# A change to a kernel

A Trainium2 kernel in Tile. Each change is traced through the code before it is run; then its result is given, and at the end why.

## The inputs

From the reference program:

~~~python
D_MODEL = 1024
BATCH = 1
SEQ = 256
DEPTH = 1
GRID_W = 64
CTX_LEN = 256
GLA_HEADS = 4
GLA_DK = 64
GLA_DV = 128
GLA_WIDTH = GLA_HEADS * GLA_DV
GATE_RANK = 16
GATE_NORMALIZER = 16.0
CHUNK = 64
POOL_WINDOWS = (2, 4, 8, 16)
POOL_GROUP = 128
POOL_WIDTH = POOL_GROUP * len(POOL_WINDOWS)
MIX_WIDTH = GLA_WIDTH + POOL_WIDTH
Q_COLS = GLA_HEADS * GLA_DK
K_COLS = GLA_HEADS * GLA_DK
V_COLS = GLA_WIDTH
G_COLS = GLA_WIDTH
A_COLS = 2 * GATE_RANK
P_COLS = POOL_WIDTH
OFF_K = Q_COLS
OFF_V = OFF_K + K_COLS
OFF_G = OFF_V + V_COLS
OFF_A = OFF_G + G_COLS
OFF_P = OFF_A + A_COLS
IN_COLS = OFF_P + P_COLS
N_GROUPS = 4
EXPERTS_PER_GROUP = 8
N_EXPERTS = N_GROUPS * EXPERTS_PER_GROUP
TOP_K_INNER = 2
D_EXPERT = 256
EPS = 1e-6
Q_BLOCK = 128
ROPE_THETA = 10000.0
GN_EPS = 1e-5
NEG_BIG = -1e30
A_HEADS = 8
A_HEAD_DIM = 64
IDX_HEADS = 8
IDX_DIM = 64
TOPK_MAX = 256
A_WIDTH = A_HEADS * A_HEAD_DIM
R_HEADS = 4
R_QK_DIM = 128
R_V_DIM = 256
R_WIDTH = R_HEADS * R_V_DIM
D_FF = 2816
def setup_inputs(seed=0):
    out = dict(first_inputs(seed))
    for name, value in second_inputs(seed + 1).items():
        if name != "x":
            out[name + "_2"] = value
    return out
def setup_inputs(seed=0):
    import zlib
    import numpy as np
    out = dict(_drawn_inputs(seed))
    spreads = {}
    factors = {'gla_norm_g': 2.784,
     'pool_scale': 3.337,
     'ffn1_norm_2': 4.737,
     'mix_norm_2': 2.789,
     'ret_gn_2': 6.997,
     'ffn2_norm_2': 5.49,
     'ple_norm_2': 8.0}
    for name, (base, spread) in spreads.items():
        noise = np.random.default_rng([zlib.crc32(name.encode()), seed]).standard_normal(out[name].shape)
        drawn = base * np.exp(spread * noise) if base else spread * noise
        out[name] = __import__('jax').numpy.asarray(drawn.astype(out[name].dtype))
    for name, factor in factors.items():
        out[name] = (out[name] * factor).astype(out[name].dtype)
    return out
~~~

## The kernel

This version passes the check below. Parts that the changes do not touch are left out, as marked.

~~~python
from contextlib import ExitStack, contextmanager
import numpy as np
import concourse.bass as bass
import concourse.tile as tile
from concourse import mybir
from concourse._compat import with_exitstack
F32 = mybir.dt.float32
F32R = mybir.dt.float32r
I32 = mybir.dt.int32
BF16 = mybir.dt.bfloat16
AF = mybir.ActivationFunctionType
ALU = mybir.AluOpType
AX = mybir.AxisListType
PSUM = bass.MemoryType.PSUM
P = 128
D = 1024
KD = 8
NE = 32
NU = 11
CAP = 32
NEG = -1e30
GONE = -3e38
TWO_PI_A = 6.28125
TWO_PI_B = float(np.float32(2 * np.pi - 6.28125))
TWO_PI_C = float(2 * np.pi - 6.28125 - float(np.float32(2 * np.pi - 6.28125)))
PI_SAFE = 3.1415925
def shape_constants():
    k = np.arange(P)[:, None]
    m = np.arange(P)[None, :]
    same = (k // 64) == (m // 64)
    blocks = [
# ... lines 32 to 34 left out
        np.concatenate([k // 64 == m[:, 0:32], k // 64 == m[:, 0:32] - 2, np.tile(np.arange(1, 33)[None, :], (P, 1)),
# ... lines 36 to 42 left out
    ]
    cst = np.stack(blocks, 1).astype(np.float32).reshape(P, -1)
    def window(n, w):
        lo = w // 2
        hi = w - 1 - lo
        i = np.arange(n)
        a, b = np.clip(i - lo, 0, n), np.clip(i + hi + 1, 0, n)
        mat = (i[None, :] >= a[:, None]) & (i[None, :] < b[:, None])
        return mat / (b - a)[:, None]
# ... lines 52 to 71 left out
def body(ctx: ExitStack, tc: tile.TileContext, I, out, dbg=None):
    nc = tc.nc
    mm = nc.tensor.matmul
    V, S, G = nc.vector, nc.scalar, nc.gpsimd
    cp = ctx.enter_context(tc.tile_pool(name="cp", bufs=1))
    xp = ctx.enter_context(tc.tile_pool(name="xp", bufs=1))
    gp4 = ctx.enter_context(tc.tile_pool(name="gp4", bufs=10))
    gp2 = ctx.enter_context(tc.tile_pool(name="gp2", bufs=7))
    gp1 = ctx.enter_context(tc.tile_pool(name="gp1", bufs=6))
    sp = ctx.enter_context(tc.tile_pool(name="sp", bufs=2))
    psa = ctx.enter_context(tc.tile_pool(name="psa", bufs=4, space=PSUM))
    psb = ctx.enter_context(tc.tile_pool(name="psb", bufs=4, space=PSUM))
    ends = {"left": ctx.enter_context(ExitStack()), "right": ctx.enter_context(ExitStack())}
    kinds, turn_of = {}, {}
    SHAPES = {"g4": ([P, 1024], F32), "raw": ([P, 2048], F32), "hi": ([P, 1024], F32R), "lo": ([P, 1024], F32R), "mw": ([P, 3, 2 * D], F32)}
    def weight_pools(side, *pools):
        ends[side].close()
        for kind in SHAPES:
            kinds[kind] = [x for x in kinds.get(kind, []) if x[0] != side]
            turn_of[kind] = 0
        for kind, bufs in pools:
            name = f"{kind}{side[0]}{sum(x[0] == side for x in kinds[kind])}"
            pool = ends[side].enter_context(tc.tile_pool(name=name, bufs=bufs, side=side, reuse_waits="tile"))
            kinds[kind] += [(side, pool)] * bufs
    def weight(kind, name=None, dt=None):
        of = kinds[kind]
        pool = of[turn_of[kind] % len(of)][1]
        turn_of[kind] += 1
        shape, dt0 = SHAPES[kind]
        return pool.tile(shape, dt or dt0, tag=kind, name=name or kind)
    def t4x(name, dt=F32):
        return weight("g4", name, dt)
    weight_pools("left", ("raw", 3), ("hi", 4), ("lo", 4), ("g4", 4))
    weight_pools("right", ("raw", 2), ("hi", 2), ("lo", 2))
    def acc():
        return psa.tile([P, 512], F32, tag="acc", name="acc")
    def bank():
        return psb.tile([P, 512], F32, tag="mm", name="mm")
    def small(n, name, bufs=2, dt=F32):
        return sp.tile([P, n], dt, tag=name, name=name, bufs=bufs)
    def t4(name, dt=F32):
        return gp4.tile([P, 1024], dt, tag="g4", name=name)
    def t2(name, dt=F32):
        return gp2.tile([P, 512], dt, tag="g2", name=name)
    def t1(name, dt=F32):
        return gp1.tile([P, 256], dt, tag="g1", name=name)
    def blocks(name, n, dt=F32, x=0):
        tiles = [(t4x if i < x else t4)(f"{name}{i}", dt).rearrange("p (a b) -> p a b", b=256) for i in range((n + 3) // 4)]
        return [tiles[k // 4][:, k % 4, :] for k in range(n)], tiles
    def blocks2(name, n, x=0):
        tiles = [(t4x if i < x else t4)(f"{name}{i}", F32R).rearrange("p (a i b) -> p a i b", a=2, i=2) for i in range(n // 2)]
        return [tiles[k // 2][:, k % 2] for k in range(n)]
    def show(name, ap):
        if dbg is not None and name in dbg:
            nc.sync.dma_start(dbg[name], ap)
    def v2(ap):
        return ap.rearrange("p (a b) -> p a b", a=2)
    def v4(ap):
        return ap.rearrange("p (a b) -> p a b", a=4)
    def load(src, a, b):
        t = weight("raw")
        v = t[:, : a * b].rearrange("p (a b) -> p a b", a=a)
        asked[:] = [nc.sync.dma_start(v, src)]
        return v
# ... lines 136 to 138 left out
    def after(instructions):
        with ExitStack() as order:
            for i in instructions:
                order.enter_context(tc.issue_after(i.ins))
            yield
    def split(raw):
        a, b = raw.shape[1], raw.shape[2]
        hi = weight("hi")
        lo = weight("lo")
        h = hi[:, : a * b].rearrange("p (a b) -> p a b", a=a)
        l = lo[:, : a * b].rearrange("p (a b) -> p a b", a=a)
        with after(behind):
            split_act(h, l, raw)
        return h, l
    def kxn(w, k0, nk, c0, n):
        return load(w[k0 * P:(k0 + nk) * P, c0:c0 + n].rearrange("(k p) f -> p k f", p=P), nk, n)
    def split_act(hi, lo, src):
        S.copy(hi, src)
        return V.tensor_tensor(lo, src, hi.bitcast(F32), op=ALU.subtract)
    newton = []
    def rsqrt(ss, n, scale, eps, name, ss2=None):
# ... lines 160 to 162 left out
        if ss2 is not None:
            if eps:
                V.tensor_scalar(v, ss, ss2, eps / scale, op0=ALU.add, op1=ALU.add)
            else:
                V.tensor_tensor(v, ss, ss2, op=ALU.add)
        elif eps:
            V.tensor_scalar(v, ss, eps / scale, None, op0=ALU.add)
        else:
            v = ss
        bits = 0x5F3759DF - float(np.log2(-f0)) * 2.0 ** 23 - 2.0 ** 31
        V.tensor_scalar(z.bitcast(I32), v.bitcast(I32), -0.5, bits, op0=ALU.mult, op1=ALU.add)
        for f in (f0, f1):
            if n == 1:
                V.tensor_scalar(t, z, v, z, op0=ALU.mult, op1=ALU.mult)
            else:
                V.tensor_tensor(t, z, v, op=ALU.mult)
                V.tensor_tensor(t, t, z, op=ALU.mult)
            if f == f0:
                V.scalar_tensor_tensor(t, t, 10.0 / 3.0 / (f * f), t, op0=ALU.subtract, op1=ALU.mult)
                V.scalar_tensor_tensor(z, t, 5.0 / f ** 4, z, op0=ALU.add, op1=ALU.mult)
            else:
                newton[:] = [V.scalar_tensor_tensor(z, t, 3.0 / (f * f), z, op0=ALU.subtract, op1=ALU.mult)]
        return z
    def rms(xt):
        ss = small(2, "rmsss", 4)
        junk = gp2.tile([P, 1024], BF16, tag="g2", name="junk")
        for i in range(2):
            c = slice(i * 512, (i + 1) * 512)
            S.activation(junk[:, c], xt[:, c], AF.Square, accum_out=ss[:, i:i + 1])
        return rsqrt(ss[:, 0:1], 1, 1.0 / D, 1e-6, "rms", ss[:, 1:2])
    def row_bcast(dst, row, n):
        nc.sync.dma_start(dst, bass.AP(tensor=row.tensor, offset=row.offset, ap=[[0, P], [1, n]]))
        return dst
    cst = cp.tile([P, 4, P], F32, name="cst")
# ... lines 197 to 199 left out
    LF, LB, SF, SB, AFW = (tri[:, i * P:(i + 1) * P] for i in range(5))
# ... lines 201 to 207 left out
    g2T = cp.tile([P, KD], F32, name="g2T")
    nc.scalar.dma_start(g2T.rearrange("p (b k) -> p b k", k=4), I["norm2_g"][0].rearrange("(b p k) -> p b k", p=P, k=4))
    xres = xp.tile([P, 2, D], F32, name="xres")
    xT2 = xp.tile([P, KD, 2, 256], F32R, name="xT2")
    xTh, xTl = xT2[:, :, 0, :], xT2[:, :, 1, :]
    cstr = cp.tile([P, 3, P], F32R, name="cstr")
    identr, onesr, strictr = (cstr[:, i, :] for i in range(3))
    CI = cp.tile([P, 2, 32], F32R, name="CI")
    vT = cp.tile([P, 36], F32, name="vT")
    sT = cp.tile([P, KD, 32], F32, name="sT")
# ... lines 218 to 227 left out
    def tok_mm(pa, lhs, w, c0, n, starts, stops, kh, skip=(0, 0)):
        raw = kxn(w, 4 * kh, 4, c0, n)
        for k2 in range(2):
            hi, lo = split(raw[:, 2 * k2:2 * k2 + 2, :])
            for s, (h_, l_) in enumerate(lhs):
                for t in range(2):
                    c = slice(t * P, (t + 1) * P)
                    for kk in range(2):
                        k = 4 * kh + 2 * k2 + kk
                        o, z = pa[s][t][:, skip[s]:n], slice(skip[s], n)
                        mm(o, h_[k][:, c], hi[:, kk, z], start=k == starts, stop=False)
                        mm(o, l_[k][:, c], hi[:, kk, z], start=False, stop=False)
                        mm(o, h_[k][:, c], lo[:, kk, z], start=False, stop=k == stops)
    def tok_panel(lhs, w, c0, n, skip=(0, 0), between=None):
        pa = [(acc(), acc()) for _ in lhs]
        for kh in range(2):
            tok_mm(pa, lhs, w, c0, n, 0, KD - 1, kh, skip)
            if between:
                between()
        return pa
    def col_block(raw, x2, nk):
        hi, lo = split(raw)
        pb = bank()
        for k in range(nk):
            mm(pb, hi[:, k, :], x2[k], start=k == 0, stop=False, skip_group_check=True)
        for k in range(nk):
            mm(pb[:, 0:256], lo[:, k, :], x2[k][:, 0:256], start=False, stop=k == nk - 1, skip_group_check=True)
        return pb
    def halves(dst, pb):
        S.copy(dst, pb[:, 256:512])
        V.tensor_tensor(dst, dst, pb[:, 0:256], op=ALU.add)
    ended = []
    def down(w, nk, hh, hl, order=None, between=None):
        pa = [[acc() for _ in range(2)] for _ in range(2)]
        order = order or list(range(0, nk, 2))
        seq = [k + kk for k in order for kk in range(2)]
        def step(k, t, hi, lo, ns=(0, 1)):
            c = slice(t * P, (t + 1) * P)
            for n in ns:
                mm(pa[t][n], hh[k][:, c], hi[:, 0, n * 512:(n + 1) * 512], start=k == seq[0], stop=False)
            for n in ns:
                mm(pa[t][n], hl[k][:, c], hi[:, 0, n * 512:(n + 1) * 512], start=False, stop=False)
            for n in ns:
                last = mm(pa[t][n], hh[k][:, c], lo[:, 0, n * 512:(n + 1) * 512], start=False, stop=k == seq[-1])
            return last
        late = []
        for k0 in order:
            if between and k0 == order[len(order) // 2]:
                between()
            raw = kxn(w, k0, 2, 0, D)
            for kk in range(2):
                parts = split(raw[:, kk:kk + 1, :])
                step(k0 + kk, 0, *parts)
                if k0 + kk in seq[-4:]:
                    late.append((k0 + kk, parts))
                else:
                    step(k0 + kk, 1, *parts)
        for n in range(2):
            for k, parts in late:
                ended[:] = [step(k, 1, *parts, ns=(n,))]
        return pa
    def ffn_pair(wg, wu, c0, hh, hl, k0):
        rg, ru = kxn(wg, 0, 8, c0[0], 256), kxn(wu, 0, 8, c0[1], 256)
        for m in range(2):
            sg, su = t1("ffsg"), t1("ffsu")
            for dst, raw in ((sg, rg), (su, ru)):
                halves(dst, col_block(raw[:, :, m * P:(m + 1) * P], xT2_, KD))
            S.activation(sg, sg, AF.Silu)
            V.tensor_tensor(sg, sg, su, op=ALU.mult)
            split_act(hh[k0 + m], hl[k0 + m], sg)
    xTh_ = [xTh[:, k, :] for k in range(KD)]
    xTl_ = [xTl[:, k, :] for k in range(KD)]
    xT2_ = [xT2[:, k].rearrange("p i c -> p (i c)") for k in range(KD)]
    b12 = t2("b12")[:12, :]
    def ada_load(k, c0, nk, n):
        return kxn(I["w_ada"][0], k, nk, c0, n)
    w_ada0 = [kxn(I["w_ada"][0], k, 1, 0, 2048) for k in range(3)]
    nc.sync.dma_start(b12, I["b_ada"][0].rearrange("(j n) -> j n", n=512))
    cin = [t4x("cin"), t4x("cin")]
    for t in range(2):
        nc.sync.dma_start(cin[t], I["ctx"][0, t * P:(t + 1) * P, :])
        nc.sync.dma_start(xres[:, t, :], I["x"][0, t * P:(t + 1) * P, :])
    def ada_row(pa, w, k, nch):
        for j in range(nch):
            mm(pa[32 * j:32 * j + 32, :], sT[:, k, :], w[:, 512 * j:512 * j + 512], start=k == 0, stop=False)
    def ada_end(pa, j0, nch):
        for j in range(nch):
            sel = ident[:12, j0 + j:j0 + j + 1].to_broadcast([12, 32])
            mm(pa[32 * j:32 * j + 32, :], sel, b12, start=False, stop=True)
        row = t2("modrow")
        S.copy(row[:32 * nch, :], pa[:32 * nch, :])
        return row
    def ada_wide(j):
        part = t4x("ada")
        G.memset(part, 0.0)
        nc.sync.dma_start(part[0:1, :], I["b_ada"][0:1, j * D:(j + 1) * D])
        return part
    def ada_step(part, j, k2):
        w = load(I["w_ada"][0, 2 * k2 * P:(2 * k2 + 2) * P, j * D:(j + 1) * D].rearrange("(k p) f -> p k f", p=P), 2, D)
        for kk in range(2):
            V.scalar_tensor_tensor(part, w[:, kk, :], sT[:, 2 * k2 + kk, 0:1], part, op0=ALU.mult, op1=ALU.add)
    def spread(part, add=None, mul=None):
        for n in range(2):
            c = slice(n * 512, (n + 1) * 512)
            pb = bank()
            mm(pb, ones, part[:, c], start=True, stop=True)
            if mul is None:
                S.copy(part[:, c], pb)
            else:
                V.scalar_tensor_tensor(part[:, c], pb, add, mul[:, c], op0=ALU.add, op1=ALU.mult)
    wa = t1("wa").rearrange("p (k f) -> p k f", f=32)
    wd = t2("wd")[:65, :]
    V.memset(wd, 0.0)
    def norm_T(src, name):
        xn = [t4("xn"), t4("xn")]
        dst, tiles = blocks(name, KD)
        rr = [rms(src[t]) for t in range(2)]
        for t in range(2):
# ... lines 346 to 358 left out
    for k in range(KD):
        w = w_ada0.pop(0) if w_ada0 else kxn(I["w_ada"][0], k, 1, 0, 2048)
        ada_row(pa, w[:, 0, :], k, 4)
    row = ada_end(pa, 0, 4)
# ... lines 363 to 366 left out
    nc.sync.dma_start(wd[64:65, :], I["b_decay"][0:1].rearrange("o d k -> o (d k)"))
    tri0 = weight("raw")[:, 0:640]
    nc.sync.dma_start(tri0, I["cst"][:, 512:])
    V.tensor_copy(tri, tri0)
# ... lines 371 to 373 left out
    modT = cp.tile([P, 4, 4, 2], F32, name="modT")
    V.tensor_copy(modT, pt.rearrange("p (s j c) -> p j s c", s=4, c=32)[:, :, :, 0:2])
    modT = modT.rearrange("p j s v -> p (j s) v")
    gaT = cp.tile([P, KD, 2], F32, name="gaT")
    V.tensor_scalar(gaT, modT[:, 8:16, :], 1.0, None, op0=ALU.add)
    V.tensor_tensor(gaT, gaT, g1T[:, :, None].to_broadcast([P, KD, 2]), op=ALU.mult)
    cTh, cTht = blocks("cTh", KD, F32R)
    cTl, cTlt = blocks("cTl", KD, F32R)
    for src, tiles, v, hs, ls in ((cT, cTt, 1, cTht, cTlt),
                                  (xT, xTt, 0, [xTh[:, 0:4, :], xTh[:, 4:8, :]], [xTl[:, 0:4, :], xTl[:, 4:8, :]])):
# ... lines 384 to 393 left out
    def gate_load():
        return [kxn(I["w_ada"][0], 4 * (k2 % 2) + 2 * (k2 // 2), 2, 5 * D, D) for k2 in range(4)]
    grow = cp.tile([P, 512], F32, name="grow")
    def gate_moe(ws_):
# ... lines 398 to 409 left out
        S.copy(grow, pa)
    wah = weight("hi", "wah")[:, :512].rearrange("p (k f) -> p k f", k=KD)
    split_act(wah[:, :, 0:32], wah[:, :, 32:64], wa)
    aT = {}
    for s, (h_, l_) in (("c", cL), ("x", xL)):
        pb = bank()
        for k in range(KD):
            for w, x in ((wah, h_[k]), (wah[:, :, 0:32], l_[k]))[::1 if k == 0 else -1]:
                mm(pb[:w.shape[2], :256], w[:, k, :], x, start=k == 0 and x is h_[0], stop=k == KD - 1 and x is h_[k])
        t = t1("aT" + s)[:65, :]
# ... lines 420 to 444 left out
    def sums(o, terms):
        n = 2 * len(terms)
        for i, (mask, x, c) in enumerate((m, x, c) for m, both, c in terms for x in both):
            mm(o, mask, x[:, c], start=i == 0, stop=i == n - 1)
# ... lines 449 to 451 left out
    def ada_some(n=None):
        for _ in range(next(ada_share) if n is None else n):
            if steps:
                j, k2 = steps.pop(0)
                if k2 == 0:
                    wide[j] = ada_wide(j)
                ada_step(wide[j], j, k2)
# ... lines 459 to 473 left out
    F_, B_ = slice(0, 256), slice(256, 512)
    for t in range(2):
        pb = bank()
        if t == 0:
            sums(pb[:, F_], [(AFW, lac[0], F_), (onesr, lac[1], F_)])
            sums(pb[:, B_], [(strictr, lac[0], B_)])
        else:
            sums(pb[:, F_], [(AFW, lac[1], F_)])
            sums(pb[:, B_], [(strictr, lac[1], B_), (onesr, lac[0], B_)])
# ... lines 483 to 492 left out
    for d in range(2):
        n0 = 0 if d == 0 else 3
        V.tensor_copy(stt[d][:, n0], v2(pb[:, d * 256:(d + 1) * 256]))
    eb, enb, est = (t4(n).rearrange("p (t d c) -> p t d c", t=2, d=2) for n in ("eb", "enb", "est"))
    dec = cp.tile([P, 2, 2, 4], F32, name="dec")
# ... lines 498 to 530 left out
    for d in range(2):
        for n in ((0, 1, 2) if d == 0 else (3, 2, 1)):
            r = slice((n % 2) * 64, (n % 2) * 64 + 64)
            pb = bank()
            for h in range(4):
                mm(pb[(h % 2) * 64:(h % 2) * 64 + 64, (h // 2) * P:(h // 2 + 1) * P],
                   est[r, n // 2, d, h * 64:(h + 1) * 64], v_[r, n // 2, h * P:(h + 1) * P],
                   start=True, stop=True)
            nn = n + 1 if d == 0 else n - 1
            for p2 in range(2):
                V.scalar_tensor_tensor(stt[d][:, nn, p2], stt[d][:, n, p2], dec[:, d, p2, n:n + 1],
                                       pb[:, p2 * P:(p2 + 1) * P], op0=ALU.mult, op1=ALU.add)
    sc = [[None, None], [None, None]]
    for t in range(2):
# ... lines 545 to 557 left out
        V.tensor_tensor(sc[t][0], sc[t][0], sc[t][1], op=ALU.add)
    catT, catt = blocks("catT", KD)
    cah, caht = blocks("cah", KD, F32R)
    cal, calt = blocks("cal", KD, F32R)
    pp = tok_panel((xL,), w_in, 1568, 512, (0, 0), ada_some)
    p_ = v2(t4("p_"))
# ... lines 564 to 586 left out
    def unit_load(src, e, pieces=1):
        t = weight("mw")
        n = 2 * D // pieces
        for c in range(0, 2 * D, n):
            nc.sync.dma_start(t[:, :len(e), c:c + n], src[:, :, c:c + n])
        return t
    def unit_loads(u, some=3):
        e = experts[u]
        a, b = e[0], e[-1] + 1
        for h in range(2):
            if h < some and (u, h) not in wi:
                wi[u, h] = unit_load(I["w_expert_in"][0, a:b, 512 * h:512 * h + 512, :].rearrange(
                    "e (p k) f -> p e (k f)", k=4), e, 4 if u == NU - 1 and h == 1 else 1)
        if some > 2 and u not in wo:
            wo[u] = unit_load(I["w_expert_out"][0, a:b].rearrange("e (p k) f -> p e (k f)", k=2), e)
    def channels(k):
        return slice(512 * (k // 4) + k % 4, 512 * (k // 4) + 512, 4)
# ... lines 604 to 640 left out
    for t in range(2):
# ... lines 642 to 655 left out
        orr.append(rsqrt(ss, 4, 1.0 / P, 1e-6, "orm"))
    weight_pools("right")
    prjw = ctx.enter_context(tc.tile_pool(name="prj", bufs=1, side="right", reuse_waits="tile")).tile(
        [P, 2, D], F32, tag="prj", name="prj")
    weight_pools("right", ("mw", 1))
    nc.sync.dma_start(prjw, I["w_ple_proj_2"][0].rearrange("(k p) f -> p k f", p=P))
    pin = v2(t2("pin"))
    nc.sync.dma_start(pin, I["p_2"][0, 0].rearrange("(t p) d -> p t d", p=P))
    pg = tok_panel((xL,), w_in, 1024, 512, (0, 0), ada_some)
    def ahead():
        columns()
        with after(asked):
            unit_loads(0, 1)
# ... lines 669 to 691 left out
    def embed(t, n):
        pprj[t, n] = acc()
        for k in range(2):
            mm(pprj[t, n], pinT[:, k, t * P:(t + 1) * P], prjw[:, k, n * 512:(n + 1) * 512], start=k == 0, stop=k == 1)
# ... lines 696 to 715 left out
    def logits(t):
        pl = bank()
        for k in range(KD):
            last = mm(pl[:, 0:40], x1T[t][:, k, :], wr[:, k, :], start=k == 0, stop=k == KD - 1)
        V.scalar_tensor_tensor(lg40[:, t, :], pl[:, 0:40], rr[t], base, op0=ALU.mult, op1=ALU.add)
        return last
    def gather_parts(t, hs=(0, 1)):
        for h in hs:
            c = slice(512 * h, 512 * h + 512)
            src = xres[:, t, c].rearrange("p (c k) -> p k c", k=4)
            S.activation(v4(xrh[:, t, c]), src, AF.Copy, scale=rr[t])
            V.scalar_tensor_tensor(v4(xrl[:, t, c]), src, rr[t], v4(xrh[:, t, c]).bitcast(F32), op0=ALU.mult,
                                   op1=ALU.subtract)
# ... lines 729 to 736 left out
    def gate_spread(row):
        for n in range(2):
            pb = bank()
            mm(pb, gsel[:, n:n + 1].to_broadcast([P, P]), row, start=True, stop=True)
            S.copy(gtm[:, n * 512:(n + 1) * 512], pb)
# ... lines 742 to 746 left out
    show("x1", xres)
    weight_pools("left", ("mw", 1), ("mw", 2))
    turn_of["mw"] = len(wi)
    for u in range(2):
        unit_loads(u)
    places, xgs = {}, {}
    def place(b):
# ... lines 754 to 757 left out
        s4 = slot4.rearrange("p t u i -> p t (u i)")[:, :, 8 * b:8 * b + n]
        for t in ((0, 1) if b == 0 else (slice(0, 2),)):
            shape = [P, n, 32] if b == 0 else [P, 2, n, 32]
            last = V.tensor_tensor(p4[:, t], (iota[:, None, :] if b == 0 else iota[:, None, None, :]).to_broadcast(shape),
                            s4[:, t, :, None].to_broadcast(shape), op=ALU.is_equal)
        places[b] = p4.rearrange("p t e s -> p t (e s)")
# ... lines 764 to 779 left out
    no, gm8, _ = tops(lg4, 1, "tg", (ALU.is_le, NEG))
# ... lines 781 to 796 left out
    slot = small(66, "slot", 1).rearrange("p (t f) -> p t f", t=2)
# ... lines 798 to 812 left out
    with after([placed]):
# ... lines 814 to 831 left out
        gate3 = cp.tile([P, 2, 33], F32, name="gate3")
# ... lines 833 to 863 left out
    def beyond():
        over = nc.values_load(mosti[0:1, 0:1], min_val=0, max_val=256)
        with tc.If(over > 0):
            go = small(64, "go", 1).rearrange("p (t f) -> p t f", t=2)
            V.tensor_tensor(go, slot[:, :, 0:32], limit[:, None, 0:32].to_broadcast([P, 2, 32]), op=ALU.is_gt)
            V.tensor_tensor(go, go, gates, op=ALU.mult)
            h2T, _ = blocks("h2T", KD)
            for k in range(KD):
                pb = bank()
# ... lines 873 to 908 left out
    def gather_mm(b, k2, pb, i, ts=(0, 1)):
        w = places[b].shape[2]
        for kk in range(2):
            k = 2 * k2 + kk
            for t in ts:
                mm(pb[:, kk * 256:kk * 256 + w], (xrh, xrl)[i][:, t, k * P:(k + 1) * P], places[b][:, t, :],
                   start=i == 0 and t == 0 and kk == 0, stop=i == 1 and t == 1, skip_group_check=True)
# ... lines 916 to 942 left out
    def tiles_of(q, w, c0):
        w = w[:, :, c0:c0 + 512]
        if q == NU - 1:
            return [w[:, 0], w[:, 0], w[:, 1], w[:, 1]]
        i = nc.s_assert_within((owner >> (2 * q)) & 3, 0, 2, skip_runtime_bounds_check_because=
                               "at most one of a unit's two bits is set: its second or its third expert is the owner")
        return [w[:, bass.ds(i, 1)]] + [w[:, i] for i in range(3)]
    def in_proj(st_, q, kh):
        if kh == 0:
            st_["hp"] = bank()
        for k2 in range(4):
            k = 4 * kh + k2
            for i, w in enumerate(tiles_of(q, wi[q, k // 4], (k % 4) * 512)):
                c = 128 * (q % 2) + 32 * i
                mm(st_["hp"][32 * i:32 * i + 32, :], xgs[q // 2][k // 4][:, k % 4, c:c + 32], w,
                   start=k == 0, stop=k == KD - 1, skip_group_check=True)
    def act(st_):
        sg = t1("esg")
        S.activation(sg, st_["hp"][:, 0:256], AF.Silu)
        V.scalar_tensor_tensor(sg, sg, st_["gs"], st_["hp"][:, 256:512], op0=ALU.mult, op1=ALU.mult)
        st_["sg"] = sg
    def turn(st_):
        tp = bank()
        for k in range(2):
            nc.tensor.transpose(tp[:, k * P:(k + 1) * P], st_["sg"][:, k:256:2], ident)
        st_["z"] = v2(t1("z"))
        V.tensor_copy(st_["z"], v2(tp[:, 0:256]))
    def out_proj(st_, q):
        oo = [bank(), bank()]
        for n in range(2):
            for k in range(2):
                for i, w in enumerate(tiles_of(q, wo[q], k * D + n * 512)):
                    r = slice(32 * i, 32 * i + 32)
                    mm(oo[n][r, :], st_["z"][:, k, r], w, start=k == 0, stop=k == 1, skip_group_check=True)
        st_["oo"] = oo
    def scatter(st_, q):
        oh, ol = t4("oh", F32R), t4("ol", F32R)
        for n in range(2):
            c = slice(n * 512, (n + 1) * 512)
            og_ = t2("og")
            V.tensor_tensor(og_, st_["oo"][n], gtm[:, c], op=ALU.mult)
            last = split_act(oh[:, c], ol[:, c], og_)
        for t in range(2):
            bk = st_["back"][:, t * P:(t + 1) * P]
            for n in range(2):
                c = slice(n * 512, (n + 1) * 512)
                mm(y[t][n], bk, oh[:, c], start=q == 0, stop=False)
                mm(y[t][n], bk, ol[:, c], start=False, stop=q == NU - 1)
        return last
    NB = (NU + 1) // 2
# ... lines 993 to 1007 left out
        if q % 2 == 0 and q // 2 + 1 < NB:
            place(q // 2 + 1)
        with tc.manual_schedule(engines={mybir.EngineType.PE}):
            if q == 0:
                gather(0, 2, pbs[2])
            in_proj(cur, q, 0)
            if q == 0:
                gather(0, 3, pbs[3])
            if q > 1:
                cur["gs"], cur["back"] = way_back(q)
            in_proj(cur, q, 1)
            if not cur.get("gs"):
                cur["gs"], cur["back"] = way_back(q)
            if q == 0:
                embed(1, 1)
            act(cur)
        if q == 0:
            for t in range(2):
                for n in range(2):
                    S.activation(prjw[:, t, n * 512:(n + 1) * 512], pprj[t, n], AF.Copy, scale=0.5)
            y += [(acc(), acc()), (acc(), acc())]
            prev = cur
            continue
        if q == 1:
            with tc.manual_schedule(engines={mybir.EngineType.PE}):
                gather(1, 0)
                turn(prev)
                gather(1, 1)
                out_proj(prev, 0)
        with tc.manual_schedule(engines={mybir.EngineType.PE}):
            scatter(prev, q - 1)
        if q == 5:
            beyond()
        with tc.manual_schedule(engines={mybir.EngineType.PE}):
            if q // 2 + 1 < NB:
                gather(q // 2 + 1, 2 * (q % 2))
            turn(cur)
            if q // 2 + 1 < NB:
                gather(q // 2 + 1, 2 * (q % 2) + 1)
            out_proj(cur, q)
        if q == 6:
            for t in range(2):
                rh, rl = t4("rh", F32R), t4("rl", F32R)
                split_act(rh, rl, xres[:, t, :])
                for n in range(2):
                    c = slice(n * 512, (n + 1) * 512)
                    mm(y[t][n], identr, rh[:, c], start=False, stop=False)
                    mm(y[t][n], identr, rl[:, c], start=False, stop=False)
        prev = cur
    scattered = scatter(prev, NU - 1)
    weight_pools("right")
    weight_pools("left", ("raw", 4), ("hi", 6), ("lo", 6), ("g4", 4))
    def gain(row):
        return row_bcast(t4("gain"), row, D)
    def scaled(t, r, g):
        xn = t4("xn")
        for n in range(2):
            c = slice(n * 512, (n + 1) * 512)
            last = V.scalar_tensor_tensor(xn[:, c], xres[:, t, c], r, g[:, c], op0=ALU.mult, op1=ALU.mult)
        return xn, last
    def scaled_T(t, r, g, xn=None):
        xn = xn or scaled(t, r, g)[0]
        for n in range(2):
            pb = bank()
            for kk in range(4):
                k = 4 * n + kk
                nc.tensor.transpose(pb[:, kk * P:(kk + 1) * P], xn[:, k * P:(k + 1) * P], ident)
            c = (slice(None), slice(4 * n, 4 * n + 4), slice(t * P, (t + 1) * P))
            last = split_act(xTh[c], xTl[c], v4(pb))
        return last
    def by_tile(norm, raws, n, each=None):
        kn = 1024 // n
        pieces = [(i, r[:, k:k + kn, :]) for i, panels in enumerate(raws) for r in panels
                  for k in range(0, r.shape[1], kn)]
        parts, outs = [[] for _ in raws], [[None, None] for _ in raws]
        ahead = 2 if norm is None or len(norm) == 3 else 0
        def rest(a=ahead, b=None):
            for i, r in pieces[a:b]:
                parts[i].append(split(r))
        for i, r in pieces[:ahead]:
            parts[i].append(split(r))
        for t in range(2):
            if norm is None:
                if t == 0:
                    rest()
            elif t == 0:
                pre, scale, g = norm[:3]
                pre(0)
                behind[:] = [scaled_T(0, scale(0), g), pre(1)]
                r1 = scale(1)
                behind.extend(norm[3:] and norm[3])
                x1 = None
                if norm[3:]:
                    rest(0, 2)
                    x1, last = scaled(1, r1, g)
                    behind.append(last)
                    rest(2, 4)
                else:
                    rest()
            else:
                behind[:] = [scaled_T(1, r1, g, x1)]
            tk = slice(t * P, (t + 1) * P)
            for c in ((slice(0, n // 2), slice(n // 2, n)) if norm is None and t == 1 else (slice(0, n),)):
                for i in range(len(raws)):
                    outs[i][t] = acc()
                    for k in range(KD):
                        hi = parts[i][k // kn][0][:, k % kn, c]
                        mm(outs[i][t][:, c], xTh[:, k, tk], hi, start=k == 0, stop=False)
                        mm(outs[i][t][:, c], xTl[:, k, tk], hi, start=False, stop=False)
                later = norm is not None and len(norm) == 4
                for tt in () if later and t == 0 else (0, 1) if later else (t,):
                    tk = slice(tt * P, (tt + 1) * P)
                    for i in range(len(raws)):
                        for k in range(KD):
                            lo = parts[i][k // kn][1][:, k % kn, c]
                            mm(outs[i][tt][:, c], xTh[:, k, tk], lo, start=False, stop=k == KD - 1)
                    if each:
                        each(tt, [o[tt] for o in outs], c)
        return outs
    def residual_norm(pa, row):
        def pre(t):
            for n in range(2):
                c = slice(n * 512, (n + 1) * 512)
                last = V.scalar_tensor_tensor(xres[:, t, c], pa[t][n], 0.5, xres[:, t, c], op0=ALU.mult, op1=ALU.add)
            return last
        return pre, lambda t: rms(xres[:, t, :]), gain(row)
    def ffn(norm, wg, wu, wdn):
        hh, _ = blocks("hh", 22, F32R, 4)
        hl, _ = blocks("hl", 22, F32R)
        raws = [[kxn(w, 0, 8, 0, 256)] for w in (wg, wu)]
        sgs = [t1("ffsg"), t1("ffsg")]
        def each(t, o, c):
            S.activation(sgs[t], o[0][:, 0:256], AF.Silu)
            V.tensor_tensor(sgs[t], sgs[t], o[1][:, 0:256], op=ALU.mult)
        def finish(t):
            pt = bank()
            for m in range(2):
                nc.tensor.transpose(pt[:, m * P:(m + 1) * P], sgs[t][:, m * P:(m + 1) * P], ident)
            for m in range(2):
                tk = slice(t * P, (t + 1) * P)
                split_act(hh[m][:, tk], hl[m][:, tk], pt[:, m * P:(m + 1) * P])
        by_tile(norm, raws, 256, each)
        finish(0)
        for j in range(1, 11):
            ffn_pair(wg, wu, (256 * j, 256 * j), hh, hl, 2 * j)
            if j == 1:
                finish(1)
        return down(wdn, 22, hh, hl)
    g_next = gain(I["ffn1_norm_2"][0])
    s1 = [small(2, "x2s1") for _ in range(2)]
    s2 = [small(2, "x2s2") for _ in range(2)]
    squares = []
    def in_turn(engine, f, *args, **kw):
        with after(turns.setdefault(engine, [])):
            turns[engine] = [f(*args, **kw)]
    turns = {"v": [scattered]}
    def pre_x2(t):
        if t:
            return turns["v"][0]
        junk = gp2.tile([P, 1024], BF16, tag="g2", name="junk")
        def square(src, dst):
            in_turn("s", S.activation, junk[:, 0:512], src, AF.Square, accum_out=dst)
        V.tensor_tensor(xres[:, 0, 0:512], y[0][0], fng[:, 0:512], op=ALU.mult)
        for t, n in ((1, 0), (0, 1), (1, 1)):
            c = slice(n * 512, (n + 1) * 512)
            in_turn("v", V.tensor_tensor, xres[:, t, c], y[t][n], fng[:, c], op=ALU.mult)
        for t in range(2):
            for n in range(2):
                c = slice(n * 512, (n + 1) * 512)
                square(y[t][n], s1[t][:, n:n + 1])
                square(xres[:, t, c], s2[t][:, n:n + 1])
        squares.extend(turns["s"])
        return turns["v"][0]
    def scale_x2(t):
        w = small(1, "x2w")
        V.tensor_scalar(w, s1[t][:, 0:1], s1[t][:, 1:2], 1e-6, op0=ALU.add, op1=ALU.mult)
        V.tensor_scalar(w, w, s2[t][:, 0:1], 1e-12 * D, op0=ALU.add, op1=ALU.add)
        return rsqrt(s2[t][:, 1:2], 1, 1.0 / D, 0.0, "rms", w)
    pa = ffn((pre_x2, scale_x2, g_next, squares), I["ffn1_w_gate_2"][0], I["ffn1_w_up_2"][0], I["ffn1_w_down_2"][0])
# ... lines 1187 to 1192 left out
    posi = cp.tile([P, 2], I32, name="posi")
    nc.sync.dma_start(posi, I["positions_2"][0].rearrange("(t p) -> p t", p=P))
    inv = cp.tile([P, 96], F32, name="inv")
    row_bcast(inv, I["invfreq"], 96)
    posf = cp.tile([P, 2], F32, name="posf")
# ... lines 1198 to 1200 left out
    sin = cp.tile([P, 2, 96], F32, name="sin")
    cos = cp.tile([P, 2, 96], F32, name="cos")
# ... lines 1203 to 1220 left out
    def rope(dst, src, t, heads, half):
        o = 0 if half == 32 else 32
        cb = cos[:, t, None, None, o:o + half].to_broadcast([P, heads, 2, half])
        sb = sin[:, t, None, o:o + half].to_broadcast([P, heads, half])
# ... lines 1225 to 1235 left out
    def rope_T(dst, pa, heads, half):
        for t in range(2):
            raw, rot = t2("zq"), t2("zr")
            S.copy(raw, pa[t])
            rope(rot, raw, t, heads, half)
            pb = bank()
            for u in range(4):
                nc.tensor.transpose(pb[:, u * P:(u + 1) * P], rot[:, u * P:(u + 1) * P], ident)
            S.copy(dst[:, :, t * P:(t + 1) * P], v4(pb))
    iqT, aqT = v4(t4("iqT")), v4(t4("aqT"))
    ikT = cp.tile([P, 256], F32, name="ikT")
    akT = cp.tile([P, 256], F32, name="akT")
    av = cp.tile([P, 2, 64], F32, name="av")
    iw = cp.tile([P, 2, 8], F32, name="iw")
    rope_T(iqT, pq, 8, 32)
    wn = weight("raw").rearrange("p (k f) -> p k f", k=KD)
    for i, c0 in enumerate((512, 1152)):
        nc.sync.dma_start(wn[:, :, i * P:(i + 1) * P], w2i[:, c0:c0 + P].rearrange("(k p) f -> p k f", p=P))
    wns = [split(wn[:, 4 * i:4 * i + 4, :]) for i in range(2)]
    for t in range(2):
        pb = acc()
        tk = slice(t * P, (t + 1) * P)
        for k in range(KD):
            wh, wl = (w[:, k % 4, :] for w in wns[k // 4])
            mm(pb[:, 0:256], xTh_[k][:, tk], wh, start=k == 0, stop=False)
            mm(pb[:, 0:256], xTl_[k][:, tk], wh, start=False, stop=False)
            mm(pb[:, 0:256], xTh_[k][:, tk], wl, start=False, stop=k == KD - 1)
        nar = t1("nar")
        S.copy(nar[:, :200], pb[:, 0:200])
        V.tensor_copy(av[:, t, :], nar[:, 64:128])
        V.tensor_scalar(iw[:, t, :], nar[:, 192:200], float(8.0 ** -0.5 * 64.0 ** -0.5), None, op0=ALU.mult)
        kk2 = t1("kk2").rearrange("p (u r d) -> p u r d", u=2, r=2)
        for u, c in ((0, 128), (1, 0)):
            rope(kk2[:, u, 0, :], nar[:, c:c + 64], t, 1, 32)
            V.tensor_copy(kk2[:, u, 1, :], kk2[:, u, 0, :])
        pb2 = bank()
        for u in range(2):
            nc.tensor.transpose(pb2[:, u * P:(u + 1) * P], kk2[:, u].rearrange("p a b -> p (a b)"), ident)
        S.copy(ikT[:, tk], pb2[:, 0:P])
        S.copy(akT[:, tk], pb2[:, P:2 * P])
    bias = []
    for t in range(2):
        n = 128 * (t + 1)
        score = t1("score")
        for hp in range(4):
            for par in range(2):
                pb = bank()
                r = slice(64 * par, 64 * par + 64)
                mm(pb[:, :n], iqT[r, hp, t * P:(t + 1) * P], ikT[r, :n], start=True, stop=True)
                rel = t1("rel")
                S.activation(rel[:, :n], pb[:, :n], AF.Relu)
                h = 2 * hp + par
                if h == 0:
                    V.tensor_scalar(score[:, :n], rel[:, :n], iw[:, t, 0:1], None, op0=ALU.mult)
                else:
                    V.scalar_tensor_tensor(score[:, :n], rel[:, :n], iw[:, t, h:h + 1], score[:, :n],
                                           op0=ALU.mult, op1=ALU.add)
        V.memset(score[0:64, n - 64:n], NEG)
        work = t1("work")
        V.tensor_copy(work[:, :n], score[:, :n])
        for _ in range(8):
            m8 = small(8, "m8")
            V.max(m8, work[:, :n])
            V.match_replace(work[:, :n], m8, work[:, :n], GONE)
        b = grow[:, 256 * t:256 * t + 256]
        V.tensor_scalar(work[:, :n], work[:, :n], 0.9 * GONE, None, op0=ALU.is_lt)
        V.scalar_tensor_tensor(work[:, :n], score[:, :n], 0.5 * NEG, work[:, :n], op0=ALU.is_gt, op1=ALU.mult)
        V.tensor_scalar(b[:, :n], work[:, :n], -NEG, NEG, op0=ALU.mult, op1=ALU.add)
        bias.append(b)
        show(f"bias{t}", b[:, :n])
    rope_T(aqT, tok_panel((xL,), w2i, 0, 512)[0], 8, 32)
    pT = [(t4x if i < 4 else t4)("pT").rearrange("p (h k q) -> p h k q", h=2, k=2) for i in range(4)]
    for t in range(2):
        n = 128 * (t + 1)
        lgt = [v4(t4("lgt")), v4(t4("lgt"))]
        for hp in range(4):
            for par in range(2):
                pb = bank()
                r = slice(64 * par, 64 * par + 64)
                h = 2 * hp + par
                mm(pb[:, :n], aqT[r, hp, t * P:(t + 1) * P], akT[r, :n], start=True, stop=True)
                V.scalar_tensor_tensor(lgt[h // 4][:, h % 4, :n], pb[:, :n], 0.125, bias[t][:, :n],
                                       op0=ALU.mult, op1=ALU.add)
        mx, sm = small(8, "mx"), small(8, "smx")
        for i in range(2):
            V.tensor_reduce(mx[:, 4 * i:4 * i + 4], lgt[i][:, :, :n], axis=AX.X, op=ALU.max)
        V.tensor_scalar(mx, mx, -1.0, None, op0=ALU.mult)
        for h in range(8):
            l = lgt[h // 4][:, h % 4, :n]
            S.activation(l, l, AF.Exp, bias=mx[:, h:h + 1], accum_out=sm[:, h:h + 1])
        V.reciprocal(sm, sm)
        for h in range(8):
            l = lgt[h // 4][:, h % 4, :n]
            S.activation(l, l, AF.Copy, scale=sm[:, h:h + 1])
            pb = bank()
            for kt in range(t + 1):
                nc.tensor.transpose(pb[:, kt * P:(kt + 1) * P], l[:, kt * P:(kt + 1) * P], ident)
            S.copy(pT[h // 2][:, h % 2, :t + 1, t * P:(t + 1) * P],
                   pb[:, :n].rearrange("p (a b) -> p a b", a=t + 1))
    ya = blocks2("ya", 4)
    ya_ = [x.rearrange("p i c -> p (i c)") for x in ya]
    for hp in range(4):
        pb = bank()
        for par in range(2):
            o = pb[64 * par:64 * par + 64, :256]
            mm(o, av[:, 0, :], pT[hp][:, par, 0, :], start=True, stop=False, skip_group_check=True)
            mm(o[:, P:256], av[:, 1, :], pT[hp][:, par, 1, P:256], start=False, stop=True, skip_group_check=True)
        split_act(ya[hp][:, 0, :], ya[hp][:, 1, :], pb[:, :256])
    rqT, rkT = v4(t4("rqT")), v4(t4("rkT"))
    rope_T(rqT, tok_panel((xL,), w2i, 1224, 512)[0], 4, 64)
    rope_T(rkT, tok_panel((xL,), w2i, 1736, 512)[0], 4, 64)
    rv = [t4("rv"), t4("rv")]
    for n in range(2):
        pa = tok_panel((xL,), w2i, 2248 + 512 * n, 512)[0]
        for t in range(2):
            S.copy(rv[t][:, 512 * n:512 * n + 512], pa[t])
    dmat = load(I["retmat"].rearrange("p (a b) -> p a b", b=256), 8, 256)
    yn = [t4("yn"), t4("yn")]
    rss = {}
    def retain_scores(h):
        rs = rss[h] = v2(t2("rs"))
        for jt in range(2):
            pb = bank()
            c = slice(jt * P, 256)
            mm(pb[:, c], rkT[:, h, jt * P:(jt + 1) * P], rqT[:, h, c], start=True, stop=True)
            V.tensor_tensor(rs[:, jt, c], pb[:, c], dmat[:, 4 * jt + h, c], op=ALU.mult)
    def retain(h):
        rs = rss[h]
        pb = bank()
        for it in range(2):
            o = pb[:, it * 256:(it + 1) * 256]
            for jt in range(it + 1):
                mm(o, rs[:, jt, it * P:(it + 1) * P], rv[jt][:, h * 256:(h + 1) * 256], start=jt == 0, stop=jt == it)
        mv = small(4, "mv").rearrange("p (t x) -> p t x", t=2)
        for it in range(2):
            bs = small(6, "bs")
            V.bn_stats(bs, pb[:, it * 256:(it + 1) * 256])
            V.bn_aggr(mv[:, it, :], bs)
        r = rsqrt(mv[:, :, 1], 2, 1.0, 1e-5, "gn")
        for it in range(2):
            V.tensor_scalar(yn[it][:, h * 256:(h + 1) * 256], pb[:, it * 256:(it + 1) * 256],
                            mv[:, it, 0:1], r[:, it:it + 1], op0=ALU.subtract, op1=ALU.mult)
    def col_pair(w, c0, nk, x2):
        raw = kxn(w, 0, nk, c0, 256)
        cpr = v2(t2("cpr"))
        for m in range(2):
            halves(cpr[:, m, :], col_block(raw[:, :, m * P:(m + 1) * P], x2, nk))
        return cpr
    def pair(tiles, k2):
        return tiles[k2 // 2][:, 2 * (k2 % 2):2 * (k2 % 2) + 2, :]
    yr = blocks2("yr", KD, 4)
    yr_ = [x.rearrange("p i c -> p (i c)") for x in yr]
    retain_scores(0)
    retain(0)
    for k2 in range(4):
        if k2 < 3:
            retain_scores(k2 + 1)
        pg_ = col_pair(w2i, 3272 + 256 * k2, KD, xT2_)
        sgr = v2(t2("sgr"))
        S.activation(sgr, pg_, AF.Silu)
        if k2 < 3:
            retain(k2 + 1)
        pb = bank()
        for m in range(2):
            k = 2 * k2 + m
            for t in range(2):
                nc.tensor.transpose(pb[:, m * 256 + t * P:m * 256 + (t + 1) * P], yn[t][:, k * P:(k + 1) * P], ident)
            V.scalar_tensor_tensor(sgr[:, m, :], pb[:, m * 256:(m + 1) * 256], rgnT[:, k:k + 1],
                                   sgr[:, m, :], op0=ALU.mult, op1=ALU.mult)
        for m in range(2):
            split_act(yr[2 * k2 + m][:, 0, :], yr[2 * k2 + m][:, 1, :], sgr[:, m, :])
    def half_tanh(dst, src):
        S.activation(dst, src, AF.Tanh, scale=0.5)
    sga, sgat = blocks("sga", KD)
    sgb, sgbt = blocks("sgb", KD)
    for k2 in range(4):
        half_tanh(pair(sgat, k2), col_pair(w2i, 4296 + 256 * k2, KD, xT2_))
    for k2 in range(4):
        half_tanh(pair(sgbt, k2), col_pair(w2i, 5320 + 256 * k2, KD, xT2_))
    mgh, mght = blocks("mgh", KD, F32R)
    mgl, mglt = blocks("mgl", KD, F32R)
    for k2 in range(4):
        g = pair(sgat, k2)
        V.scalar_tensor_tensor(g, g, 1.0, col_pair(I["w_branch_a_2"][0], 256 * k2, 4, ya_),
                               op0=ALU.add, op1=ALU.mult)
    for k2 in range(4):
        g, a = pair(sgbt, k2), pair(sgat, k2)
        V.scalar_tensor_tensor(g, g, 1.0, col_pair(I["w_branch_b_2"][0], 256 * k2, KD, yr_),
                               op0=ALU.add, op1=ALU.mult)
        V.tensor_tensor(g, g, a, op=ALU.add)
        split_act(pair(mght, k2), pair(mglt, k2), g)
    norm = residual_norm(down(I["w_out_2"][0], 8, mgh, mgl), I["ffn2_norm_2"][0])
    pa = ffn(norm, I["ffn2_w_gate_2"][0], I["ffn2_w_up_2"][0], I["ffn2_w_down_2"][0])
    show("x4", xres)
    pre, scale, g_next = residual_norm(pa, I["ple_norm_2"][0])
    pres = [pre(0)]
    r0 = scale(0)
    pres.append(pre(1))
    r1 = scale(1)
    prj = [prjw[:, t, :] for t in range(2)]
    show("x5", xres)
    fg = row_bcast(t4x("fg"), I["final_norm_2"], D)
    gt = [t4x("gt"), t4("gt")]
    fss = small(6, "fss", 1).rearrange("p (t n) -> p t n", t=2)
    junk = gp2.tile([P, 1024], BF16, tag="g2", name="junk")
    def gated(t, ps, a, b, i):
        c = slice(a, b)
        half_tanh(gt[t][:, c], ps)
        V.scalar_tensor_tensor(gt[t][:, c], gt[t][:, c], 1.0, prj[t][:, c], op0=ALU.add, op1=ALU.mult)
        last = V.tensor_tensor(xres[:, t, c], xres[:, t, c], gt[t][:, c], op=ALU.add)
        S.activation(junk[:, c], xres[:, t, c], AF.Square, accum_out=fss[:, t, i:i + 1])
        return last
    pg0 = by_tile((lambda t: pres[t], lambda t: (r0, r1)[t], g_next), [[kxn(I["w_ple_gate_2"][0], 4 * kh, 4, 0, 512) for kh in range(2)]], 512)[0]
    for t in range(2):
        gated(t, pg0[t], 0, 512, 0)
    part, rs = [None, None], [None, None]
    def finish(t, o, c):
        for i in range(c.start // 256, c.stop // 256):
            last = gated(t, o[0][:, 256 * i:256 * i + 256], 512 + 256 * i, 768 + 256 * i, 1 + i)
            if i == 0:
                part[t] = small(1, "fs1")
                V.tensor_tensor(part[t], fss[:, t, 0:1], fss[:, t, 1:2], op=ALU.add)
        if c.stop < 512:
            return
        rs[t] = rsqrt(part[t], 1, 1.0 / D, 1e-6, "rms", fss[:, t, 2:3])
        if t == 0:
            end(0, slice(0, 512))
        else:
            xg = t2("xfg")
            V.tensor_tensor(xg, xres[:, 1, 0:512], fg[:, 0:512], op=ALU.mult)
            S.activation(gt[1][:, 0:512], xg, AF.Copy, scale=rs[1])
            with after([last]):
                end(0, slice(512, 1024))
            end(1, slice(512, 768))
            nc.sync.dma_start(out[0, P:, 0:512], gt[1][:, 0:512])
            end(1, slice(768, 1024))
    def end(t, c):
        V.scalar_tensor_tensor(gt[t][:, c], xres[:, t, c], rs[t], fg[:, c], op0=ALU.mult, op1=ALU.mult)
        nc.sync.dma_start(out[0, t * P:(t + 1) * P, c], gt[t][:, c])
    by_tile(None, [[kxn(I["w_ple_gate_2"][0], 4 * kh, 4, 512, 512) for kh in range(2)]], 512, finish)
_INS = [
    "x", "c", "ctx", "c_ctx", "w_ada", "b_ada", "norm1_g", "w_in", "w_decay", "b_decay", "gla_norm_g", "w_pool",
    "pool_scale", "w_out", "norm2_g", "w_router_group", "w_router_expert", "w_expert_in", "w_expert_out",
    "final_norm_g", "p_2", "positions_2", "ffn1_norm_2", "ffn1_w_gate_2", "ffn1_w_up_2", "ffn1_w_down_2",
    "mix_norm_2", "w_in_2", "ret_gn_2", "w_branch_a_2", "w_branch_b_2", "w_out_2", "ffn2_norm_2",
    "ffn2_w_gate_2", "ffn2_w_up_2", "ffn2_w_down_2", "ple_norm_2", "w_ple_gate_2", "w_ple_proj_2", "final_norm_2",
]
def kernel(**inputs):
    import concourse.bacc as _bacc
    import concourse.tile as _tile
    from concourse import mybir as _mybir
    from concourse.bass_utils import run_bass_kernel_spmd as _run
    nc = _bacc.Bacc("TRN2", target_bir_lowering=False, num_devices=1)
    arrays, aps = {}, {}
    named = {n: np.ascontiguousarray(inputs[n]) for n in _INS}
    named.update(shape_constants())
    for name, a in named.items():
        arrays[f"in_{name}_dram"] = a
        aps[name] = nc.dram_tensor(f"in_{name}_dram", a.shape, _mybir.dt.from_np(a.dtype), kind="ExternalInput").ap()
    o = nc.dram_tensor("out_0_dram", (1, 256, 1024), _mybir.dt.float32, kind="ExternalOutput").ap()
# ... lines 1496 to 1500 left out
~~~

## The check

Each version is built for the chip and then run in the instruction-level simulator with its race detector on. The run must end, and the outputs must be finite and agree with the reference within bounds. A version can fail by a data race, a semaphore race, a deadlock, NaN or inf, wrong values, a read of memory that it has not written, or a refusal by the build. The simulator fills memory that was never written with NaN and refuses most reads of bytes that still belong to an earlier tile. Tile gives a tile its slot at its first write; tiles of one tag take their slots in the order in which the code first writes them, while other ready work may be reordered; a deadlock over slots is found when the kernel is built.

## Change 1, to the kernel above

~~~diff
--- before.py
+++ after.py
@@ -1056,7 +1056,7 @@
         prev = cur
     scattered = scatter(prev, NU - 1)
     weight_pools("right")
-    weight_pools("left", ("raw", 4), ("hi", 6), ("lo", 6), ("g4", 4))
+    weight_pools("left", ("raw", 5), ("hi", 6), ("lo", 6), ("g4", 2))
     def gain(row):
         return row_bcast(t4("gain"), row, D)
     def scaled(t, r, g):
@@ -1132,7 +1132,7 @@
             return last
         return pre, lambda t: rms(xres[:, t, :]), gain(row)
     def ffn(norm, wg, wu, wdn):
-        hh, _ = blocks("hh", 22, F32R, 4)
+        hh, _ = blocks("hh", 22, F32R, 2)
         hl, _ = blocks("hl", 22, F32R)
         raws = [[kxn(w, 0, 8, 0, 256)] for w in (wg, wu)]
         sgs = [t1("ffsg"), t1("ffsg")]
@@ -1304,7 +1304,7 @@
         bias.append(b)
         show(f"bias{t}", b[:, :n])
     rope_T(aqT, tok_panel((xL,), w2i, 0, 512)[0], 8, 32)
-    pT = [(t4x if i < 4 else t4)("pT").rearrange("p (h k q) -> p h k q", h=2, k=2) for i in range(4)]
+    pT = [(t4x if i < 2 else t4)("pT").rearrange("p (h k q) -> p h k q", h=2, k=2) for i in range(4)]
     for t in range(2):
         n = 128 * (t + 1)
         lgt = [v4(t4("lgt")), v4(t4("lgt"))]
@@ -1383,7 +1383,7 @@
         return cpr
     def pair(tiles, k2):
         return tiles[k2 // 2][:, 2 * (k2 % 2):2 * (k2 % 2) + 2, :]
-    yr = blocks2("yr", KD, 4)
+    yr = blocks2("yr", KD, 2)
     yr_ = [x.rearrange("p i c -> p (i c)") for x in yr]
     retain_scores(0)
     retain(0)
@@ -1435,7 +1435,7 @@
     prj = [prjw[:, t, :] for t in range(2)]
     show("x5", xres)
     fg = row_bcast(t4x("fg"), I["final_norm_2"], D)
-    gt = [t4x("gt"), t4("gt")]
+    gt = [t4("gt"), t4("gt")]
     fss = small(6, "fss", 1).rearrange("p (t n) -> p t n", t=2)
     junk = gp2.tile([P, 1024], BF16, tag="g2", name="junk")
     def gated(t, ps, a, b, i):
~~~

### Trace

1. Hunks in order.
 - Left pools after the last scatter: "raw" 4→5 buffers, "g4" 4→2.
 - `hh` in `ffn`: 6 tiles, of which 2 rather than 4 come from the left "g4" pool. The other 4 come from `gp4`, which has `bufs=10`.
 - `pT`: 2 left, 2 in `gp4`.
 - `yr`: 2 left, 2 in `gp4`.
 - `gt`: both tiles now in `gp4`; `fg` stays left.
 No shape, dtype, PSUM bank or index changes.

2. Space. A raw slot is 2048*4 = 8192 bytes and a g4 slot 4096. Before: 4*8192 + 4*4096 = 49152. After: 5*8192 + 2*4096 = 49152. "hi" and "lo" are unchanged and `gp4` keeps its ten slots, so the total is equal. The left side's earlier occupants are closed by `ends[side].close()`, and the new pools carry `reuse_waits="tile"`, so a shifted raw/hi/lo boundary still waits on the former "mw" tiles.

3. Does `weight` still index properly? `kinds["g4"]` now holds two entries of one pool, `turn_of` is reset to 0, and `turn_of % 2` always selects that pool. Closed.

4. `ffn`, first call. `i < x` with x=2 puts hh tiles 0 and 1 left, hh 2..5 in `gp4`, and all six hl in `gp4`. All stay live until `down`, so 4+6 = 10, exactly ten. Question: can a tile that must outlive them hold an eleventh slot?
 - First writes run gain, xn0, xn1, then hl0 in `finish(0)`. Pairs follow: j=1 fills tile 0, j=2 and 3 tile 1, j=4 and 5 tile 2, up to j=10, which fills blocks 20, 21 in tile 5.
 - The gain is last read by `scaled(1, r1, g)` and each xn by the transposes in `scaled_T`. Both precede `finish(0)`, and neither needs hh or hl.
 - oh, ol, rh and rl end with the scatter and identity matmuls, which need nothing from `ffn`.
 The ten slots therefore come free without a cycle.

5. Next gain after `down`. `residual_norm` writes `gain(row)` while all ten may be occupied, so this eleventh tile waits for a release. Does `down` need it? `down` reads only hh, hl and weights loaded by earlier-written `kxn` calls. Its matmuls end and release the slots, then the gain DMA runs. This costs time only. The call itself for the mixer norm is in left-out lines, but the same form is printed for ffn2 and ple.

6. `pT`. hh tiles 0, 1 have been read by `down` before pT0, pT1 need the two left slots. In `gp4`: iqT is finished after scoring; aqT 1, lgt 2, pT2 and pT3 2, then the second t's lgt 2. Even with iqT this is 8 ≤ 10. Is an unwritten part of pT read? At t=0 only k=0 is written for q 0:128. The reader of k=1 is `pT[hp][:, par, 1, P:256]`, written at t=1 with `:t + 1`. Closed, whichever pool serves it.

7. `yr`, the tightest middle stretch. ya 2 tiles, rqT, rkT, rv 2, yn 2 = 8; pT is dead after the ya matmuls. `yr[2*k2+m]` lies in tile k2: k2=0 and 1 write left tiles once pT0 and pT1 are released; k2=2 and 3 write `gp4`, giving 8+2 = 10. rqT and rkT are last used by `retain_scores(3)` at k2=2, so slack even appears at k2=3. `dmat` is one raw slot of five. No eleventh live tile.

8. Branches. sga first writes follow the loop, when rqT, rkT, rv and yn end: ya 2, yr 2, sga 2, sgb 2 = 8. Branch a consumes ya. In branch b, k2=0 writes mgh0 and mgl0, k2=2 writes mgh1 and mgl1: yr 2 + sga 2 + sgb 2 + mgh 2 + mgl 2 = 10, with yr still needed by later `col_pair`s. Could ya hold slots here? Its last readers are the `col_block` matmuls of branch a, which are written earlier and need no mg tile. Ten suffice. The following gain waits for sga, sgb or yr, all of which end without it.

9. ffn2 repeats step 4: sga, sgb, yr and mg are all finished by `w_out`'s `down`, before hl0. The left slots for hh0, hh1 follow yr0, yr1, whose readers are branch b's matmuls.

10. Ending. `fg` takes a left slot after hh0 or hh1 is read by `down`. `gp4` sees gain, xn 2, gt 2 = 5. Each gt column range is written by `half_tanh` before its reads; `gt[1][:, 0:512]` is rewritten before its DMA. Same shape and dtype as before, so every operand stays legal.

11. Raw 5: an additional slot only loosens loads; the ordering lists `asked` and `behind` hold instructions, not slots. Left-out temporaries in the rope and mixer lines could use `t4x` or `t4`; nothing printed shows a conflict.

12. Weighing: space is equal, data contents are unchanged, and the peak of ten is met exactly in `ffn`, at `yr` and in branch b. The riskiest new access is mgh1/mgl1 as ninth and tenth tiles, closed by branch a's loop having used up `ya_`. The forecast is a pass, with leftover risk of a slot deadlock from an unseen long-lived `gp4` tile.

Verdict before the run: it passes the check (chance of passing: 88 in 100).

### Result

The version passed the check. It also gave the right result on a Trainium2 chip.

## Why change 1 passed

A near version deadlocked:

~~~text
DeadlockException: Deadlock detected!
Tile hh2_3329 (needed by I-3930, InstTensorCopy from kernel.py::156) is waiting for a slot of tag 'g4' of pool 'g4l0' (bufs=2); all of that tag's slots are held by hh0_3327, hh1_3328.
Tile ffsu_4149 (needed by I-4194, InstTensorCopy from kernel.py::257) is waiting for a slot of tag 'g1' of pool 'gp1' (bufs=6); all of that tag's slots are held by ffsg_3880, ffsg_3932, ffsg_3988, ffsg_4040, ffsg_4096, ffsg_4148.
Tile mm_4285 (needed by I-4286, InstMatmult from kernel.py::252) is waiting for a slot of tag 'mm' (without tag= or offset=, a tile's tag is its name) of pool 'psb' (bufs=4); all of that tag's slots are held by mm_4177, mm_4210, mm_4233, mm_4262.
[cut]
~~~

From that version to this one:

~~~diff
--- before.py
+++ after.py
@@ -1133,5 +1133,5 @@
         return pre, lambda t: rms(xres[:, t, :]), gain(row)
     def ffn(norm, wg, wu, wdn):
-        hh, _ = blocks("hh", 22, F32R, 4)
+        hh, _ = blocks("hh", 22, F32R, 2)
         hl, _ = blocks("hl", 22, F32R)
         raws = [[kxn(w, 0, 8, 0, 256)] for w in (wg, wu)]
@@ -1305,5 +1305,5 @@
         show(f"bias{t}", b[:, :n])
     rope_T(aqT, tok_panel((xL,), w2i, 0, 512)[0], 8, 32)
-    pT = [(t4x if i < 4 else t4)("pT").rearrange("p (h k q) -> p h k q", h=2, k=2) for i in range(4)]
+    pT = [(t4x if i < 2 else t4)("pT").rearrange("p (h k q) -> p h k q", h=2, k=2) for i in range(4)]
     for t in range(2):
         n = 128 * (t + 1)
@@ -1384,5 +1384,5 @@
     def pair(tiles, k2):
         return tiles[k2 // 2][:, 2 * (k2 % 2):2 * (k2 % 2) + 2, :]
-    yr = blocks2("yr", KD, 4)
+    yr = blocks2("yr", KD, 2)
     yr_ = [x.rearrange("p i c -> p (i c)") for x in yr]
     retain_scores(0)
@@ -1436,5 +1436,5 @@
     show("x5", xres)
     fg = row_bcast(t4x("fg"), I["final_norm_2"], D)
-    gt = [t4x("gt"), t4("gt")]
+    gt = [t4("gt"), t4("gt")]
     fss = small(6, "fss", 1).rearrange("p (t n) -> p t n", t=2)
     junk = gp2.tile([P, 1024], BF16, tag="g2", name="junk")
~~~

The easiest place to break was `ffn`. `blocks("hh", 22, F32R, 2)` makes six hh tiles, two from the left "g4" pool and four from `gp4`; `hl` adds six more. All live until `down` reads them, so `gp4` holds 4 + 6 = 10 against `bufs=10`, and the left pool holds 2 against `("g4", 2)`.

The near version kept 4 as the last argument. hh0 and hh1 filled both left slots, and hh2 asked for a third. The message says so: hh2 waits on 'g4l0' (bufs=2), "held by hh0_3327, hh1_3328". Neither can be released before `down` reads them, and `down`'s weight tiles are first written behind those of the later `ffn_pair`s, which are held up behind the write of hh2. The waits of ffsu and mm are likely knock-on effects of the stopped `ffn`.

`pT` with `i < 4` and `yr` with 4 asked the two-slot pool for four tiles live together in the same way; those alone were not run. In the passing kernel before the change, `("g4", 4)` covered all three.

The rule comes from the code and the message: tiles of one tag that must be live together may not exceed its slots. Here the left demand is two each time and `gp4` needs at most ten. The build found the near version's deadlock, so no program of it reached a chip.

The trace in hindsight. Step 4 decided it, with 4 + 6 = 10 in `gp4`; step 3 gives the two left slots, and steps 6 and 7 extend the count to `pT` and `yr`.

Step 7 is false in "giving 8+2 = 10": before `yr[4]` is written at k2=2, `retain_scores(3)` and `retain(3)` already hold the last reads of rqT, rkT and rv, so the tiles that must coexist are ya 2, yn 2 and one yr tile, five. Step 8 is false in "yr 2 + sga 2 + sgb 2 + mgh 2 + mgl 2 = 10": sga0 and sgb0 have their last reads at k2=1, before mgh1 and mgl1 are first written at k2=2, so at most eight must coexist there. Step 12 repeats both counts: "the peak of ten is met exactly in `ffn`, at `yr` and in branch b"; of these three only `ffn` needs ten.

The pass settles the doubt in steps 11 and 12 about an unseen long-lived `gp4` tile; steps 5 and 11 touched left-out lines.

To carry over. When a pool's `bufs` is cut, count for every caller the tiles of that tag that must be live together, and count the pool that receives the moved tiles in the same way.
